# A change to a kernel

A Trainium2 kernel in raw Bass for eight cores. Each change is traced through the code before it is run; then its result is given, and at the end why.

## The inputs

From the reference program:

~~~python
D_MODEL = 1024
BATCH = 1
SEQ = 1024
DEPTH = 1
CHUNK = 64
PLE_DIM = 256
EPS = 1e-6
A_HEADS = 8
A_HEAD_DIM = 64
A_WIDTH = A_HEADS * A_HEAD_DIM
A_LOOKBACK = 8
A_BAND = A_LOOKBACK + 1
REL_CLIP = 128
N_REL = 2 * REL_CLIP + 1
B_HEADS = 4
B_KEY_DIM = 128
B_VAL_DIM = 128
B_QK_WIDTH = B_HEADS * B_KEY_DIM
B_V_WIDTH = B_HEADS * B_VAL_DIM
CONV_WIDTH = 4
B_CONV_CH = 2 * B_QK_WIDTH + B_V_WIDTH
D_FF = ((8 * D_MODEL // 3 + 255) // 256) * 256
N_BRANCH = 2
SPLIT_A = 3 * A_WIDTH
SPLIT_CONV = SPLIT_A + B_CONV_CH
SPLIT_Z = SPLIT_CONV + B_V_WIDTH
SPLIT_BETA = SPLIT_Z + B_HEADS
SPLIT_DECAY = SPLIT_BETA + B_HEADS
D_IN = SPLIT_DECAY + N_BRANCH * D_MODEL
kernel_name = "hybrid_chunked_attn_gated_deltanet_block"
_drawn_inputs = setup_inputs
def setup_inputs(seed: int = 0) -> dict:
    key = jax.random.key(seed)
    ks = jax.random.split(key, 24)
    f32 = jnp.float32
    def nrm(k, shape, scale):
        return jax.random.normal(k, shape, f32) * scale
    def gain(k, shape):
        return 1.0 + 0.1 * jax.random.normal(k, shape, f32)
    x = jax.random.normal(ks[0], (BATCH, SEQ, D_MODEL), f32)
    p = jax.random.normal(ks[1], (DEPTH, BATCH, SEQ, PLE_DIM), f32)
    g_mix = gain(ks[2], (DEPTH, D_MODEL))
    w_in = nrm(ks[3], (DEPTH, D_MODEL, D_IN), D_MODEL ** -0.5)
    conv_w = nrm(ks[4], (DEPTH, CONV_WIDTH, B_CONV_CH), CONV_WIDTH ** -0.5)
    a_log = jnp.log(jax.random.uniform(ks[5], (DEPTH, B_HEADS), f32, 1.0, 16.0))
    dt = jnp.exp(jax.random.uniform(ks[6], (DEPTH, B_HEADS), f32,
                                    np.log(1e-3), np.log(1e-1)))
    dt_bias = dt + jnp.log(-jnp.expm1(-dt))
    rel_bias = nrm(ks[7], (DEPTH, A_HEADS, N_REL), 0.1)
    w_onorm = gain(ks[8], (DEPTH, B_VAL_DIM))
    w_branch_a = nrm(ks[9], (DEPTH, A_WIDTH, D_MODEL), A_WIDTH ** -0.5)
    w_branch_b = nrm(ks[10], (DEPTH, B_V_WIDTH, D_MODEL), B_V_WIDTH ** -0.5)
    w_out = nrm(ks[11], (DEPTH, D_MODEL, D_MODEL), D_MODEL ** -0.5)
    g_ffn = gain(ks[12], (DEPTH, D_MODEL))
    w_gate_up = nrm(ks[13], (DEPTH, D_MODEL, 2 * D_FF), D_MODEL ** -0.5)
    w_down = nrm(ks[14], (DEPTH, D_FF, D_MODEL), D_FF ** -0.5)
    g_ple = gain(ks[15], (DEPTH, D_MODEL))
    w_ple_gate = nrm(ks[16], (DEPTH, D_MODEL, D_MODEL), D_MODEL ** -0.5)
    w_ple_proj = nrm(ks[17], (DEPTH, PLE_DIM, D_MODEL), PLE_DIM ** -0.5)
    g_final = gain(ks[18], (D_MODEL,))
    return {"x": x, "p": p, "g_mix": g_mix, "w_in": w_in, "conv_w": conv_w,
            "a_log": a_log, "dt_bias": dt_bias, "rel_bias": rel_bias, "w_onorm": w_onorm,
            "w_branch_a": w_branch_a, "w_branch_b": w_branch_b, "w_out": w_out,
            "g_ffn": g_ffn, "w_gate_up": w_gate_up, "w_down": w_down,
            "g_ple": g_ple, "w_ple_gate": w_ple_gate, "w_ple_proj": w_ple_proj,
            "g_final": g_final}
def setup_inputs(seed=0):
    import zlib
    import numpy as np
    out = dict(_drawn_inputs(seed))
    spreads = {}
    factors = {'rel_bias': 8.0, 'g_ple': 3.601}
    for name, (base, spread) in spreads.items():
        noise = np.random.default_rng([zlib.crc32(name.encode()), seed]).standard_normal(out[name].shape)
        drawn = base * np.exp(spread * noise) if base else spread * noise
        out[name] = __import__('jax').numpy.asarray(drawn.astype(out[name].dtype))
    for name, factor in factors.items():
        out[name] = (out[name] * factor).astype(out[name].dtype)
    return out
~~~

## The kernel

This version passes the check below. Parts that the changes do not touch are left out, as marked.

~~~python
import numpy as np
import concourse.bass as bass
from concourse import mybir
from contextlib import ExitStack
CORES, P, D = 8, 128, 1024
S = 1024
KT = D // P
HALF = KT // 2
TILES = S // P
OWN = S - P
A_HEADS, A_DIM, LOOKBACK, REL_CLIP, CHUNK = 8, 64, 8, 128, 64
PAIRS = A_HEADS // 2
WINDOW = 5 * P
OLD = S - WINDOW
HALFW = WINDOW // 2
VALUE_TILES = WINDOW // P
BANK = 512
B_HEADS, B_DIM, CONV = 4, 128, 4
FEATS = 2 * B_HEADS
Q_COLS = P + 4
SUB = 32
ROUNDS = TILES // 2
MATS = TILES * B_HEADS
D_FF = 2816
GROUP = 256
GROUPS = D_FF // GROUP
EPS = 1e-6
NEG = -1e30
C_IDENT, C_ONES, C_CUM, C_MASK, C_ONORM, C_FOLD = 0, P, 2 * P, 3 * P, 4 * P, 5 * P
N_CONST = C_FOLD + 8
P_GMIX, P_CONV = 0, KT
P_ALOG = P_CONV + 12 * CONV
P_DTB = P_ALOG + B_HEADS
P_EPS = P_DTB + B_HEADS
P_G8 = P_EPS + 4
N_PARAM = P_G8 + 8 * KT
THIRDS = ((0, OLD), (OLD, OLD + HALFW), (OLD + HALFW, S))
class Job:
    def __init__(self, kind, pieces, tokens=None, feature=None):
        self.kind, self.pieces, self.tokens, self.feature = kind, pieces, tokens, feature
        self.width = BANK if tokens is None else tokens[1] - tokens[0]
OWN_ORDER = (("conv_q", 0), ("key", 0), ("conv_q", 1), ("key", 1), ("query", 0), ("conv_q", 2), ("key", 2), ("query", 1),
# ... lines 43 to 45 left out
    def held(kind, feature, spans):
        nonlocal n
        for span in spans:
            jobs.append(Job(kind, [(n, k, k) for k in range(KT)], span, feature))
        n += 1
# ... lines 51 to 66 left out
JOBS, N_EARLY = early_jobs()
Z_JOB = next(j for j, job in enumerate(JOBS) if job.kind == "z")
FIRST_MID = JOBS[Z_JOB].pieces[0][0]
def late_jobs(first):
    jobs, order, n = {}, [], first
    def stream(name, start, end):
        nonlocal n
        jobs.setdefault(name, Job("tokens", [])).pieces.extend((n + (k - start) // 2, k % 2, k) for k in range(start, end))
        order.append((name, start, end))
        n += (end - start) // 2
    def halves(names):
        for part in range(2):
            for name in names:
                stream(name, part * HALF, (part + 1) * HALF)
# ... lines 81 to 96 left out
LATE, LATE_ORDER, N_BLOCKS = late_jobs(N_EARLY)
FIRST_LATE = LATE[("out", 0)].pieces[0][0]
N_WIDE = FIRST_MID
JOB_MARK, BLOCK_MARK, MARKED = {}, {}, set()
_count = 0
VALUE_JOBS = [j for j, job in enumerate(JOBS) if job.kind == "value"]
# ... lines 103 to 106 left out
def job_of(name):
    return LATE[name] if isinstance(name, tuple) else JOBS[name]
# ... lines 109 to 119 left out
EARLY_RAW, WIDE_RAW, EARLY_W, MID_W, LATE_W = 2, 1 + TILES, 3, 4, 5
OLD_W = EARLY_W + MID_W + LATE_W
FIRST_OLD = 2 * B_HEADS
RAW = EARLY_RAW + WIDE_RAW
MORE_AT = tuple(FIRST_LATE + n for n in (4,5,6,9,10,16))
RAW_SLOT = [n % EARLY_RAW if n < N_WIDE else (n - N_WIDE + EARLY_RAW) % RAW for n in range(MORE_AT[0])]
# ... lines 126 to 129 left out
def raw_slot(n):
    return RAW_SLOT[n]
def w_slot(n):
    if n < FIRST_OLD:
        return n % EARLY_W
    if n < FIRST_MID:
        return (2, 0, OLD_W, 1)[(n - FIRST_OLD) % (EARLY_W + 1)]
    if n < FIRST_LATE:
        turn = (n - FIRST_MID) % (MID_W + EARLY_W)
        return EARLY_W + turn if turn < MID_W else (turn - MID_W + 2) % EARLY_W
    turn = (n - FIRST_LATE) % (EARLY_W + LATE_W)
    if turn < LATE_W:
        return EARLY_W + MID_W + turn
    return (w_slot(FIRST_LATE - EARLY_W) + turn - LATE_W) % EARLY_W
def before(slot_of, n):
    users = [m for m in range(n) if slot_of(m) == slot_of(n)]
    return (users[-1] if users else None), len(users)
def weights_before(n):
    last = before(w_slot, n)[0]
    if w_slot(n) == OLD_W and last is None:
        return FIRST_OLD - 1
    if last is None and n >= FIRST_LATE:
        s = w_slot(n) - EARLY_W - MID_W
        return max(m for m in range(FIRST_LATE) if w_slot(m) - EARLY_W in (max(s - 1, 0), min(s, MID_W - 1)))
    if last is None and n >= FIRST_MID:
        return max(job.pieces[-1][0] for job in JOBS if job.kind in ("key", "value"))
    return last
RAW_BEFORE = [before(raw_slot, n) for n in range(N_BLOCKS)]
W_BEFORE = [weights_before(n) for n in range(N_BLOCKS)]
LAST_OLD = max(j for j, job in enumerate(JOBS) if job.tokens is not None and job.tokens[0] < OLD)
FIRST_IN_OLD = next(n for n in range(N_BLOCKS) if w_slot(n) == OLD_W)
def mark_before(n):
    return JOB_MARK[LAST_OLD] if n == FIRST_IN_OLD else BLOCK_MARK[W_BEFORE[n]]
def makeable(b):
    n = 0
    while n + 1 < N_BLOCKS and (W_BEFORE[n + 1] is None or W_BEFORE[n + 1] <= b):
        n += 1
    return n
FIRST_JOBS = 3
ATTENTION_SLOTS = A_HEADS + 2
# ... lines 170 to 187 left out
PIECES = steps_of_pieces()
ATTENTION0 = len(PIECES) - ATTENTION_SLOTS
ENDED = [[j for j, i in pieces if i == KT - 1] for pieces in PIECES]
_begun = [max((JOBS[j].pieces[i][0] for j, i in pieces), default=0) for pieces in PIECES]
BEGUN = [max(_begun[:n + 1]) for n in range(len(PIECES))]
CONV_JOBS = [j for j, job in enumerate(JOBS) if job.kind == "conv"]
LAST_THIRD = {JOBS[j].feature: n for n, j in enumerate(CONV_JOBS) if JOBS[j].tokens[1] == S}
CONV_FEATURES = [JOBS[j].feature for j, job in enumerate(JOBS)
                 if job.kind == "conv_q" or job.kind == "conv" and job.tokens[1] == S]
def bank_number(j):
    if j <= VALUE_JOBS[-1]:
        return (0, 4, 1, 5, 6)[JOBS[j].feature] if j in VALUE_JOBS else j % 4
    return (j - VALUE_JOBS[-1] - 1) % 2
ON_BANK_BEFORE = [max((m for m in range(j) if bank_number(m) == bank_number(j)), default=None) for j in range(len(JOBS))]
EMPTIED_BY_ACT = [job.kind in ("value", "z", "gate") for job in JOBS]
EMPTIED = [sum(1 for m in range(j + 1) if EMPTIED_BY_ACT[m] == EMPTIED_BY_ACT[j]) for j in range(len(JOBS))]
def end_of(j):
    return next((n for n, js in enumerate(ENDED) if j in js), -1)
HEAD_STEPS = (4, 6, 9, 12)
INVERSE0 = 15
SOLVES_AT = {15: 1, 16: 3, 17: 3, 18: 3, 19: 3, 20: 3, 21: 3, 22: 3, 23: 3, 24: 3, 25: 2}
TAPS_AT = {2: 31, 3: 37}
SILUS_AT = (24, 24, 39, 40)
# ... lines 211 to 214 left out
    def put(step, name, n=0):
        at.setdefault(step, []).append((name, n))
# ... lines 217 to 277 left out
STAGES = stages()
SILU_ORDER = []
# ... lines 280 to 282 left out
SILUS_OF_V = max(SILU_ORDER.index(f) for f in range(B_HEADS)) + 1
def count_before(name, step, place):
    return sum(1 for n in range(step + 1) for at, (what, _) in enumerate(STAGES[n])
               if what == name and (n < step or at < place))
WIDE_STEP = ATTENTION0 - 7
WEIGHTS_BY = []
# ... lines 289 to 294 left out
def weights_by(step):
    return WEIGHTS_BY[step] if step >= 0 else EARLY_W - 1
def raw_order():
    def freed(n):
        if n < N_WIDE:
            return next(s for s in range(len(PIECES)) if weights_by(s - 1) >= n - EARLY_RAW)
        t = n - N_WIDE - 1
        return LEVELS0 + 8 if t < 0 else RECURSION0 + 3 * t + (0 if t else 2)
    first = N_WIDE + WIDE_RAW
    return sorted(range(EARLY_RAW, first), key=lambda n: (freed(n), n)) + list(range(first, N_BLOCKS))
RAW_ORDER = raw_order()
def hybrid_block(nc, x_t, x_own, p_t, blocks, consts_d, params_d, gains_d, bias_d, out_d, gc_rows):
    f32, f32r = mybir.dt.float32, mybir.dt.float32r
    ALU, ACT, AX = mybir.AluOpType, mybir.ActivationFunctionType, mybir.AxisListType
    ctx = ExitStack()
    with ctx:
        BASE, K = 16512, 1024
        PAD = CONV - 1
        def at(name, shape, dt, offset):
            return nc.alloc_sbuf_tensor_at(name, shape, dt, offset=BASE + int(offset) + (64 if offset >= 104 * K else 0))
# ... lines 315 to 318 left out
        SQUARES_BY_DVE = (2, 5)
        SQUARE_SUMS = ((0, 1, 2), (2, 3, 3), (0, 2, 3), (4, 5, 4), (6, 7, 6))
# ... lines 321 to 331 left out
        qb = at("qb", [P, B_HEADS, P], f32, 20 * K)
        gcb = [at(f"gcb{n}", [P, TILES, P], f32, (114 + 4 * n) * K) for n in range(2)]
        dec7 = at("dec7", [P, B_HEADS, P], f32, 122 * K)
        squared = at("squared", [P, TILES, P], f32, 124 * K)
# ... lines 336 to 338 left out
        Y = at("Y", [P, SUB, SUB], f32, 118 * K)
# ... lines 340 to 342 left out
        ROUND = 2 * B_HEADS
# ... lines 344 to 346 left out
        def four(name, offset):
            return at(name, [P, B_HEADS, P], f32, offset * K)
# ... lines 349 to 359 left out
        mT = [at(f"mT{n}", [P, KT, P], f32r, (108 + 4 * n) * K) for n in range(2)]
        x_res = at("x_res", [P, D], f32, 18 * K)
        prod = [at(f"prod{n}", [P, BANK], f32, (96 + 2 * n) * K) for n in range(2)]
        merged = at("merged", [P, D], f32, 118 * K)
        out_sb = at("out_sb", [P, D], f32, 118 * K)
        hT = [at(f"hT{n}", [P, KT, P], f32r, (96 + 4 * n) * K) for n in range(2)]
        junk = at("junk", [P, D], f32, 104 * K)
        gains = [at(f"gain{n}", [P, D], f32, o * K) for n, o in enumerate((144, 0, 4))]
        xg = at("xg", [P, D], f32, 140 * K)
        sig = [at(f"sig{n}", [P, BANK], f32, (144 + 2 * n) * K) for n in range(2)]
        hidT = [[at(f"hidT{g}{n}", [P, 2, P], f32r, (148 + 2 * g + n) * K) for n in range(2)] for g in range(2)]
        hid = [at(f"hid{n}", [P, GROUP], f32, (156 + n) * K) for n in range(2)]
        sil = [at(f"sil{n}", [P, GROUP], f32, (158 + n) * K) for n in range(2)]
        p_raw = at("p_raw", [P, 2, P], f32, 160 * K)
        pT_ple = [at(f"pT_ple{n}", [P, 2, P], f32r, (161 + n) * K) for n in range(2)]
        consts = at("consts", [P, N_CONST], f32, 164 * K)
        off = [164 * K + 4 * N_CONST]
        def tiny(name, n):
            off[0] += (n * 4 + 31) // 32 * 32
            return at(name, [P, n], f32, off[0] - (n * 4 + 31) // 32 * 32)
        params = tiny("params", N_PARAM)
        gates8 = tiny("gates8", TILES * 8)
        (sp_a, sp_b, beta, g_log, neg_gc, gam, ngam, kds, g_end, gdiff, gc_sb, lb, c_b, c_w, c_k, ss, ln_ss, rk, rinv
         ) = (tiny(n, MATS) for n in
              "sp_a sp_b beta g_log neg_gc gam ngam kds g_end gdiff gc_sb lb c_b c_w c_k ss ln_ss rk rinv".split())
        rate, ssq, ln_q, rq, gam_q, sso, ln_o, ro = (tiny(n, 4) for n in "rate ssq ln_q rq gam_q sso ln_o ro".split())
        nmax, row_sum, r_sum = tiny("nmax", 2), tiny("row_sum", 4), tiny("r_sum", 2)
        rstd_tok, neg_own = tiny("rstd_tok", 40), tiny("neg_own", 8)
        ssx, ss_eps, ln_x, rstd_x = tiny("ssx", 8), tiny("ss_eps", 4), tiny("ln_x", 4), tiny("rstd_x", 4)
        assert off[0] <= 171 * K
        raw = [at(f"raw{s}", [P, 1024], f32, (171 + 4 * s) * K) for s in range(EARLY_RAW)]
        raw += [at(f"raw{EARLY_RAW + s}", [P, 1024], f32, (60 + 4 * s if s else 203) * K) for s in range(WIDE_RAW)]
        raw += [at(f"raw{RAW + s}", [P, 1024], f32, o * K) for s, o in enumerate((128, 132, 136, 8, 12, 124))]
        w_early = [[at(f"w{s}_{n}", [P, 1024], f32r, (179 + 8 * s + 4 * n) * K) for n in range(2)] for s in range(EARLY_W)]
        w_old = [at(f"wo{n}", [P, 1024], f32r, 4 * n * K) for n in range(2)]
        w_late = [[at(f"wl{s}_{n}", [P, 1024], f32r, (24 + 20 * n + 4 * s) * K) for n in range(2)] for s in range(LATE_W)]
        def w_part(n, a):
            s = w_slot(n)
            if s < EARLY_W:
                return w_early[s][a][:, :]
            if s < EARLY_W + MID_W:
                s -= EARLY_W
                return h_new[:, a, 2 * s:2 * s + 2, 0:BANK]
            if s == OLD_W:
                return w_old[a][:, :]
            return w_late[s - EARLY_W - MID_W][a][:, :]
        def w_columns(n, a, part):
            w = w_part(n, a)
            return w[:, part, :] if EARLY_W <= w_slot(n) < EARLY_W + MID_W else w[:, part * BANK:(part + 1) * BANK]
        def raw_block(n):
            r = raw[raw_slot(n)][:, :]
            return r.rearrange("p (k n) -> p k n", k=2) if EARLY_W <= w_slot(n) < EARLY_W + MID_W else r
        ident = consts[:, C_IDENT:C_IDENT + P]
        ones = consts[:, C_ONES:C_ONES + P]
        cum = consts[:, C_CUM:C_CUM + P]
        decay_mask = consts[:, C_MASK:C_MASK + P]
        onorm = consts[:, C_ONORM:C_ONORM + P]
        fold = consts[0:16, C_FOLD:C_FOLD + 8]
        eps_col = params[:, P_EPS:P_EPS + 1]
        acc2 = ctx.enter_context(nc.psum_tensor("acc2", [P, 2 * BANK], f32))
        pair_a = ctx.enter_context(nc.psum_tensor("pair_a", [P, 2 * BANK], f32))
        one2 = ctx.enter_context(nc.psum_tensor("one2", [P, 2 * BANK], f32))
        pair_b = ctx.enter_context(nc.psum_tensor("pair_b", [P, 2 * BANK], f32))
        acc = [acc2[:, n * BANK:(n + 1) * BANK] for n in range(2)]
        one = [one2[:, n * BANK:(n + 1) * BANK] for n in range(2)]
        banks = [*acc, pair_a[:, 0:BANK], pair_a[:, BANK:2 * BANK], *one, pair_b[:, BANK:2 * BANK]]
        def by_head(bank):
            return bank.rearrange("p (h i) -> p h i", i=P)
        def blocks_of(bank, n):
            return bank.rearrange("p (m i) -> p m i", i=n)
        tok_ps, kk_ps = by_head(one2[:, :]), by_head(pair_b[:, :])
        turn_ps, state_ps = by_head(one[0]), by_head(one[1])
        kq_ps, q_ps = by_head(pair_b[:, 0:BANK]), by_head(pair_b[:, BANK:2 * BANK])
        n32_ps = [blocks_of(pair_a[:, n * BANK:n * BANK + BANK // 2], SUB) for n in range(2)]
        u32_ps = [blocks_of(pair_a[:, n * BANK + BANK // 2:(n + 1) * BANK], SUB) for n in range(2)]
        n64_ps = u64_ps = blocks_of(pair_b[:, 0:BANK], 64)
        def sem(name):
            return ctx.enter_context(nc.semaphore(name))
        def sems(names):
            return [sem(n) for n in names.split()]
        params_loaded, consts_loaded, own_loaded, p_loaded, out_stored = sems(
            "params_loaded consts_loaded own_loaded p_loaded out_stored")
        x_loaded = [sem(f"x_loaded{k}") for k in range(KT)]
        raw_loaded = [sem(f"raw_loaded{s}") for s in range(RAW + len(MORE_AT))]
        mask_loaded = [sem(f"mask_loaded{s}") for s in range(2)]
        gain_loaded = [sem(f"gain_loaded{n}") for n in range(3)]
        gcb_loaded = [sem(f"gcb_loaded{s}") for s in range(2)]
        bias_loaded = [sem(f"bias_loaded{n}") for n in range(A_HEADS // 2)]
        gc_stored = sem("gc_stored")
        hi_made, lo_made, multiplied, emptied_dve, emptied_act = sems(
            "hi_made lo_made multiplied emptied_dve emptied_act")
        h_hi_made, h_lo_made, sq_act, sq_added, sum_ready, rstd_made, rows_made, cols_ready, cols_read = sems(
            "h_hi_made h_lo_made sq_act sq_added sum_ready rstd_made rows_made cols_ready cols_read")
        wg_zeroed, wg_hi, wg_made, g8_ready = sems("wg_zeroed wg_hi wg_made g8_ready")
        rate_made, decay_in, decay_ln, g_made, gc_ready, gc_read, gct_ready, gct_made, gc_done, gdiff_made = sems(
            "rate_made decay_in decay_ln g_made gc_ready gc_read gct_ready gct_made gc_done gdiff_made")
        tap_made, conv_made, silu_made = sems("tap_made conv_made silu_made")
        tok_ready, kk_ready, squares_made, ss_made, r_made, cb_made, dec_made, kdec_made, aT_made, diag_made, ck_made = sems(
            "tok_ready kk_ready squares_made ss_made r_made cb_made dec_made kdec_made aT_made diag_made ck_made")
        tt_made, inv_made, spread_made, spread_pool, t64_made, n32_ready, ns32_made, u32_ready, t32_made, n64_ready, ns64_made, u64_ready, tt_final = sems(
            "tt_made inv_made spread_made spread_pool t64_made n32_ready ns32_made u32_ready t32_made n64_ready ns64_made u64_ready tt_final")
        v_ready, vtok_made, ks_ready, R_made, tr_ready, w_made, ds_ready, kept_made, state_made = sems(
            "v_ready vtok_made ks_ready R_made tr_ready w_made ds_ready kept_made state_made")
        kq_ready, q_made, pT_made, qs_ready, oq_made, gamq_made, o_made, o_inv_made, o_normed, yb_made = sems(
            "kq_ready q_made pT_made qs_ready oq_made gamq_made o_made o_inv_made o_normed yb_made")
        sc_ready, sc_read, max_made, pr_made, prT_ready, prT_made, oa_ready, ya_made = sems(
            "sc_ready sc_read max_made pr_made prT_ready prT_made oa_ready ya_made")
        yT_ready, yT_hi, yT_lo, merged_made, mT_ready, mT_hi, mT_lo = sems(
            "yT_ready yT_hi yT_lo merged_made mT_ready mT_hi mT_lo")
        x_made, x_sq, xg_made, hT_ready, hT_hi, hT_lo, rstdx_made = sems(
            "x_made x_sq xg_made hT_ready hT_hi hT_lo rstdx_made")
        sil_made, hid_made, hidT_ready, hidT_hi, hidT_lo, p_hi, p_lo, sig_made, out_act, out_dve, merge_read, gate_made, z_made, quarter_ready = sems(
            "sil_made hid_made hidT_ready hidT_hi hidT_lo p_hi p_lo sig_made out_act out_dve merge_read gate_made z_made quarter_ready")
        def lo_wait(eng, n):
            eng.wait_ge(lo_made, n + 1)
        def make_hi(act, n):
            act.wait_ge(raw_loaded[raw_slot(n)], 16 * (RAW_BEFORE[n][1] + 1))
            if W_BEFORE[n] is not None:
                act.wait_ge(multiplied, mark_before(n))
            nc.scalar.activation(w_part(n, 0), raw_block(n), ACT.Copy).then_inc(hi_made, 1)
        def make_lo(dve, n):
            dve.wait_ge(hi_made, n + 1)
            nc.vector.tensor_tensor(w_part(n, 1), raw_block(n), w_part(n, 0).bitcast(f32), ALU.subtract).then_inc(lo_made, 1)
        class Ahead:
            def __init__(self, make):
                self.make, self.next = make, 0
            def to(self, last):
                while self.next <= min(last, N_BLOCKS - 1):
                    self.make(self.next)
                    self.next += 1
        def bank_of(j):
            return banks[bank_number(j)]
        def job_done(eng, name):
            eng.wait_ge(multiplied, JOB_MARK[name])
        def emptied(eng, j):
            eng.wait_ge(emptied_act if EMPTIED_BY_ACT[j] else emptied_dve, EMPTIED[j])
        def last_block(name, end=None):
            return LATE[name].pieces[-1 if end is None else end - 1][0]
        def lead(g):
            return (2, 2, 1)[g] if g < 3 else 4
        def tile_of(t):
            return slice(t * P, (t + 1) * P)
        def window(tokens):
            return slice(tokens[0] - OLD, tokens[1] - OLD)
        def half_of(c):
            return slice(c * BANK, (c + 1) * BANK)
        def col(a, t, h):
            return a[:, t * B_HEADS + h:t * B_HEADS + h + 1]
        def cols(a, t):
            return a[:, t * B_HEADS:(t + 1) * B_HEADS].unsqueeze(2).to_broadcast([P, B_HEADS, P])
        def of_head(a, h):
            return a[:, :].rearrange("p (t h) -> p h t", h=B_HEADS)[:, h, :]
        def mats(r):
            return slice(ROUND * r, ROUND * (r + 1))
        def quarter(n):
            return slice(SUB * n, SUB * (n + 1))
        def tap(f, w):
            return params[:, P_CONV + CONV * f + w:P_CONV + CONV * f + w + 1]
        def moved(buf, s):
            return buf[:, PAD - s:PAD - s + S].rearrange("p (t i) -> p t i", i=P)
        LOWER, UPPER = slice(0, 64), slice(64, P)
        block = ctx.enter_context(nc.Block())
        @block.sync
        def _(sp):
            sp.dma_start(params[:, :], params_d).then_inc(params_loaded, 16)
            sp.dma_start(raw[0][:, :], blocks[0]).then_inc(raw_loaded[0], 16)
            for k in range(KT):
                sp.dma_start(x_sb[:, k, :], x_t[k]).then_inc(x_loaded[k], 16)
            sp.dma_start(raw[1][:, :], blocks[1]).then_inc(raw_loaded[1], 16)
            sp.dma_start(consts[:, :], consts_d).then_inc(consts_loaded, 16)
            for n in RAW_ORDER:
                last = RAW_BEFORE[n][0]
                if n in MORE_AT:
                    s = MORE_AT.index(n)
                    if s == 5:
                        sp.wait_ge(yT_ready, 2)
                    else:
                        sp.wait_ge(sc_read, (4, 4, 5, A_HEADS, A_HEADS)[s])
                elif last is None:
                    t = n - N_WIDE - 1
                    if t < 0:
                        sp.wait_ge(spread_made, 1)
                        sp.wait_ge(spread_pool, ROUNDS - 1)
                    elif t == 0:
                        sp.wait_ge(tr_ready, 1)
                    else:
                        sp.wait_ge(R_made, t)
                    if t == TILES - 1:
                        sp.wait_ge(kq_ready, 1)
                else:
                    lo_wait(sp, last)
                sp.dma_start(raw[raw_slot(n)][:, :], blocks[n]).then_inc(raw_loaded[raw_slot(n)], 16)
            for c, made in ((0, out_act), (1, out_dve)):
                sp.wait_ge(made, 1)
                sp.dma_start(out_d[:, half_of(c)], out_sb[:, half_of(c)]).then_inc(out_stored, 16)
            sp.wait_ge(out_stored, 32)
        @block.gpsimd
        def _(pool):
            g = nc.gpsimd
            masks = consts_d[:, C_MASK:C_MASK + P].unsqueeze(1).to_broadcast([P, TILES, P])
            def load_gc(h):
                src = gc_rows.rearrange("(t h) i -> h t i", h=B_HEADS)[h].unsqueeze(0).to_broadcast([P, TILES, P])
                pool.dma_start(gcb[h % 2][:, :, :], masks).then_inc(mask_loaded[h % 2], 16)
                pool.wait_ge(mask_loaded[h % 2], 16 * (h // 2 + 1))
                pool.dma_start(gcb[h % 2][:, :, :], src, accum_op=ALU.add).then_inc(gcb_loaded[h % 2], 16)
            for step in range(ATTENTION0):
                for name, n in STAGES[step]:
                    if name == "gc":
                        pool.wait_ge(gc_stored, 16)
                        pool.wait_ge(consts_loaded, 16)
                        load_gc(0)
                        load_gc(1)
                    if name == "diag" and n < B_HEADS - 1:
                        pool.wait_ge(aT_made, n + 1)
                        if n + 2 < B_HEADS:
                            load_gc(n + 2)
                        for q in range(4):
                            g.tensor_copy(Lc[quarter(q), n::B_HEADS, :], aT_all[quarter(q), n::B_HEADS, quarter(q)])
                        pool.drain().then_inc(diag_made, 1)
                    if name == "spread":
                        if n == 0:
                            pool.wait_ge(tt_made, 1)
                            for T in T64:
                                g.memset(T[quarter(0), :, quarter(1)], 0.0)
                            pool.drain()
                        if n == 0:
                            pool.wait_ge(inv_made, 1)
                        else:
                            for q in range(4):
                                g.tensor_scalar(aT_all[quarter(q), mats(n), quarter(q)], TTc[quarter(q), mats(n), :], -1.0,
                                                None, ALU.mult)
                            pool.drain().then_inc(spread_pool, 1)
                        if n >= 2:
                            pool.wait_ge(n64_ready, n - 1)
                        g.tensor_copy(T64[n % 2][quarter(0), :, quarter(0)], Tc[quarter(0), mats(n), :])
                        g.tensor_copy(T64[n % 2][quarter(1), :, quarter(1)], Tc[quarter(1), mats(n), :])
                        pool.drain().then_inc(t64_made, 1)
        @block.scalar
        def _(act):
            A = nc.scalar.activation
            loaded = [None]
            def table(name):
                if loaded[0] != name:
                    nc.scalar.preload_act_table_set(name)
                    loaded[0] = name
            def log_exp():
                table("natural_log_exp_and_others")
            ahead = Ahead(lambda n: make_hi(act, n))
            def square_sums(src, scratch, sums):
                for h in range(B_HEADS):
                    A(scratch[:, h, :], src[:, h, :], ACT.Square, accum_out=sums[:, h:h + 1])
                act.drain()
            log_exp()
            act.wait_ge(params_loaded, 16)
            A(rate[:, :], params[:, P_ALOG:P_ALOG + B_HEADS], ACT.Exp).then_inc(rate_made, 1)
            act.wait_ge(wg_zeroed, 1)
            A(wg[:, :, 0:8], params[:, P_G8:].rearrange("p (k c) -> p k c", c=8), ACT.Copy).then_inc(wg_hi, 1)
            def square(k):
                A(sq[k][:, :], x_sb[:, k, :], ACT.Square).then_inc(sq_act, 1)
            ahead.to(0)
            for k in range(KT):
                act.wait_ge(x_loaded[k], 16)
                gain = params[:, P_GMIX + k:P_GMIX + k + 1]
                A(h_old[0][:, k, :], x_sb[:, k, 0:OLD], ACT.Copy, scale=gain).then_inc(h_hi_made, 1)
                A(h_new[:, 0, k, :], x_sb[:, k, OLD:S], ACT.Copy, scale=gain).then_inc(h_hi_made, 1)
                if k not in SQUARES_BY_DVE:
                    square(k)
            ahead.to(EARLY_W - 1)
            act.wait_ge(sum_ready, 1)
            A(rstd[:, :], pair_b[:, :], ACT.Ln, bias=eps_col, scale=1.0 / D)
            act.drain()
            A(rstd[:, :], rstd[:, :], ACT.Exp, scale=-0.5).then_inc(rstd_made, 1)
            def silu(f):
                act.wait_ge(conv_made, CONV_FEATURES.index(f) + 1)
                table("silu_and_others")
                dst = kvb[:, :, f, :] if f < FEATS else qb[:, f - FEATS, :]
                A(dst, dst, ACT.Silu).then_inc(silu_made, 1)
            def empty(j):
                job_done(act, j)
                c = JOBS[j].feature
                if JOBS[j].kind == "value":
                    A(va_tok[:, c, :], bank_of(j), ACT.Copy, scale=rstd_tok[:, 8 * c:8 * c + 1]).then_inc(emptied_act, 1)
                elif c == 0:
                    log_exp()
                    A(z_sb[:, :], bank_of(j), ACT.Copy, scale=rstd_tok[:, 32:33])
                    A(z_unit[:, :], bank_of(j), ACT.Exp, scale=neg_own[:, 0:1]).then_inc(emptied_act, 1)
                else:
                    A(gate_sb[:, half_of(c - 1)], bank_of(j), ACT.Copy, scale=rstd_tok[:, 32:33]
                      ).then_inc(emptied_act, 1)
            def ended_before(step):
                if step:
                    return ENDED[step - 1]
                return range(FIRST_JOBS)
            for step in range(ATTENTION0):
                for j in ended_before(step):
                    if j in VALUE_JOBS[:3]:
                        empty(j)
                for name, n in STAGES[step]:
                    if name == "tap":
                        emptied(act, CONV_JOBS[LAST_THIRD[n] - 1])
                        A(kvb[:, 0:5, n, :], moved(convin[n % 2], 0)[:, 0:5, :], ACT.Copy, scale=tap(n, CONV - 1)
                          ).then_inc(tap_made, 1)
                    if name == "tap_end":
                        emptied(act, CONV_JOBS[LAST_THIRD[n]])
                        A(kvb[:, 5:, n, :], moved(convin[n % 2], 0)[:, 5:, :], ACT.Copy, scale=tap(n, CONV - 1)
                          ).then_inc(tap_made, 1)
                    if name == "silu":
                        silu(n)
                    if name == "decay":
                        log_exp()
                        act.wait_ge(decay_in, 1)
                        both = gates8[:, :].rearrange("p (t c) -> p t c", c=8)
                        A(sp_a[:, :].rearrange("p (t c) -> p t c", c=4), both[:, :, 0:4], ACT.Exp, scale=-1.0)
                        A(sp_b[:, :].rearrange("p (t c) -> p t c", c=4), both[:, :, 4:8], ACT.Exp, scale=-1.0)
                        act.drain()
                        A(lb[:, :], sp_a[:, :], ACT.Ln, bias=1.0)
                        A(sp_b[:, :], sp_b[:, :], ACT.Ln, bias=1.0).then_inc(decay_ln, 1)
                    if name == "cum":
                        log_exp()
                        act.wait_ge(gc_ready, 1)
                        A(gc_sb[:, :], one[1][:, 0:MATS], ACT.Copy).then_inc(gc_read, 1)
                        A(neg_gc[:, :], one[1][:, 0:MATS], ACT.Copy, scale=-1.0)
                        A(gam[:, :], one[1][:, 0:MATS], ACT.Exp).then_inc(gc_read, 1)
                        A(g_end[:, :], one[1][:, MATS:2 * MATS], ACT.Exp).then_inc(gc_read, 1)
                    if name == "gc":
                        act.wait_ge(gct_ready, 1)
                        A(gc_t[:, :], pair_b[0:MATS, 0:P], ACT.Copy).then_inc(gct_made, 1)
                        act.wait_ge(gct_made, 1)
                        act.dma_start(gc_rows, gc_t[:, :]).then_inc(gc_stored, 16)
                        log_exp()
                        act.wait_ge(gdiff_made, 1)
                        A(kds[:, :], gdiff[:, :], ACT.Exp).then_inc(gc_done, 1)
                    if name == "tok":
                        act.wait_ge(tok_ready, n + 1)
                        A(squared[:, :, :], tok_ps, ACT.Square).then_inc(squares_made, 1)
                    if name == "norm":
                        log_exp()
                        act.wait_ge(ss_made, n + 1)
                        A(of_head(ln_ss, n), of_head(ss, n), ACT.Ln, bias=eps_col)
                        act.drain()
                        A(of_head(rk, n), of_head(ln_ss, n), ACT.Exp, scale=-0.5)
                        A(of_head(rinv, n), of_head(ln_ss, n), ACT.Exp, scale=0.5).then_inc(r_made, 1)
                    if name == "prep":
                        log_exp()
                        act.wait_ge(gcb_loaded[n % 2], 16 * (n // 2 + 1))
                        act.wait_ge(cb_made, n + 1)
                        own = TILES - 1
                        A(dec7[:, n, :], gcb[n % 2][:, own, :], ACT.Exp, bias=col(neg_gc, own, n))
                        for t in range(TILES):
                            last = A(gcb[n % 2][:, t, :], gcb[n % 2][:, t, :], ACT.Exp, bias=col(c_b, t, n))
                        last.then_inc(dec_made, 1)
                    if name == "spread" and n == 0:
                        act.wait_ge(tt_made, 1)
                        for q in range(4):
                            last = A(aT_all[quarter(q), mats(n), quarter(q)], TTc[quarter(q), mats(n), :], ACT.Copy, scale=-1.0)
                        last.then_inc(spread_made, 1)
                    if name == "diag" and n == B_HEADS - 1:
                        act.wait_ge(aT_made, B_HEADS)
                        for q in range(4):
                            last = A(Lc[quarter(q), n::B_HEADS, :], aT_all[quarter(q), n::B_HEADS, quarter(q)], ACT.Copy)
                        last.then_inc(diag_made, 1)
                        act.wait_ge(ck_made, 1)
                        for t in range(TILES):
                            last = A(kdec_all[:, n, t, :], tok_ps[:, t, :], ACT.Copy, scale=col(c_k, t, n))
                        last.then_inc(kdec_made, 1)
                    if name == "n32":
                        act.wait_ge(n32_ready, n + 1)
                        A(Ns32[quarter(1), :, :], n32_ps[0][quarter(1), :, :], ACT.Copy)
                        A(Ns32[quarter(3), :, :], n32_ps[1][quarter(3), :, :], ACT.Copy).then_inc(ns32_made, 1)
                    if name == "u32":
                        act.wait_ge(u32_ready, n + 1)
                        A(aT_all[quarter(0), mats(n), quarter(1)], u32_ps[0][quarter(0), :, :], ACT.Copy)
                        A(T64[n % 2][quarter(1), :, quarter(0)], u32_ps[0][quarter(1), :, :], ACT.Copy, scale=-1.0)
                        A(aT_all[quarter(2), mats(n), quarter(3)], u32_ps[1][quarter(2), :, :], ACT.Copy
                          ).then_inc(t32_made, 1)
                    if name == "n64":
                        act.wait_ge(n64_ready, n + 1)
                        A(Ns64[UPPER, :, :], n64_ps[UPPER, :, :], ACT.Copy).then_inc(ns64_made, 1)
                    if name == "u64":
                        act.wait_ge(u64_ready, n + 1)
                        A(aT_all[LOWER, mats(n), UPPER], u64_ps[LOWER, :, :], ACT.Copy).then_inc(tt_final, 1)
                    if name == "vtok":
                        act.wait_ge(v_ready, n + 1)
                        for h in range(B_HEADS):
                            last = A(kvb[:, n, h, :], turn_ps[:, h, :], ACT.Copy, scale=col(rinv, n, h))
                        last.then_inc(vtok_made, 1)
                    if name == "tr" and 1 <= n < TILES - 1:
                        act.wait_ge(state_made, n)
                        for h in range(B_HEADS):
                            last = A(kept[:, h, :], state[:, h, :], ACT.Copy, scale=col(g_end, n, h))
                        last.then_inc(kept_made, 1)
                    if name == "kq":
                        act.wait_ge(kq_ready, 1)
                        log_exp()
                        square_sums(q_ps, oq, ssq)
                        A(ln_q[:, :], ssq[:, :], ACT.Ln, bias=eps_col)
                        act.drain()
                        A(rq[:, :], ln_q[:, :], ACT.Exp, scale=-0.5).then_inc(q_made, 1)
                    if name == "qs":
                        act.wait_ge(qs_ready, 1)
                        act.wait_ge(gamq_made, 1)
                        for h in range(B_HEADS):
                            last = A(oq[:, h, :], kq_ps[:, h, :], ACT.Copy, scale=gam_q[:, h:h + 1])
                        last.then_inc(oq_made, 1)
                    if name == "bias":
                        act.wait_ge(tr_ready, (3, 5, TILES, TILES)[n])
                        if n == A_HEADS // 2 - 1:
                            act.wait_ge(ds_ready, TILES - 1)
                        two = slice(2 * n, 2 * n + 2)
                        act.dma_start(bias[:, two, :], bias_d[:, two, :]).then_inc(bias_loaded[n], 16)
                    if name == "osum":
                        act.wait_ge(o_made, 1)
                        log_exp()
                        square_sums(o_sb, oq, sso)
                        A(ln_o[:, :], sso[:, :], ACT.Ln, bias=eps_col, scale=1.0 / B_DIM)
                        act.drain()
                        A(ro[:, :], ln_o[:, :], ACT.Exp, scale=-0.5).then_inc(o_inv_made, 1)
                ahead.to(weights_by(step))
                for j in ended_before(step - 1) if step else ():
                    if JOBS[j].kind == "conv_q":
# ... lines 780 to 823 left out
            def round_half(dst, c, src, ready, count, made):
                act.wait_ge(ready, count)
                A(dst[:, 4 * c:4 * c + 4, :], by_head(src), ACT.Copy).then_inc(made, 1)
# ... lines 827 to 833 left out
            def squares(n, c):
                log_exp()
                act.wait_ge(x_made, 2 * n + c + 1)
                A(junk[:, half_of(c)], x_res[:, half_of(c)], ACT.Square, accum_out=ssx[:, 2 * n + c:2 * n + c + 1])
                act.drain()
                if c == 0:
                    A(ss_eps[:, n:n + 1], ssx[:, 2 * n:2 * n + 1], ACT.Identity, bias=eps_col, scale=1.0 / D)
                    act.drain()
            def own_rstd(n):
                A(ln_x[:, n:n + 1], ssx[:, 2 * n + 1:2 * n + 2], ACT.Ln, bias=ss_eps[:, n:n + 1], scale=1.0 / D)
                act.drain()
                A(rstd_x[:, n:n + 1], ln_x[:, n:n + 1], ACT.Exp, scale=-0.5).then_inc(rstdx_made, 1)
# ... lines 846 to 883 left out
            def quarter_of(q):
                return slice(BANK + q * GROUP, BANK + (q + 1) * GROUP)
# ... lines 886 to 911 left out
        def _(dve):
            V = nc.vector
# ... lines 914 to 921 left out
            def add_squares(n):
                a, b, by_act = SQUARE_SUMS[n]
                dve.drain()
                dve.wait_ge(sq_act, by_act)
                TTs(sq[a][:, :], sq[a][:, :], sq[b][:, :], ALU.add).then_inc(sq_added, 1)
# ... lines 927 to 940 left out
            def taps(buf, f):
                dst = kvb[:, :, f, :]
                dve.drain()
                dve.wait_ge(tap_made, 2 * (LAST_THIRD[f] // 3) + 2)
                for s in range(1, CONV):
                    if s > 1:
                        dve.drain()
                    last = STT(dst, moved(buf, s), tap(f, CONV - 1 - s), dst, ALU.mult, ALU.add)
                return last
            def taps_of_query(dst, src, f):
                dve.drain()
                last = TS(dst, src[:, Q_COLS - P:], tap(f, CONV - 1), None, ALU.mult)
                for s in range(1, CONV):
                    dve.drain()
                    last = STT(dst, src[:, Q_COLS - P - s:Q_COLS - s], tap(f, CONV - 1 - s), dst, ALU.mult, ALU.add)
                return last
# ... lines 957 to 978 left out
            def finish_query(j):
                f = JOBS[j].feature
                dve.drain()
                TTs(cq[:, :], cq[:, :], rstd[:, S - Q_COLS:S], ALU.mult)
                taps_of_query(qb[:, f - FEATS, :], cq[:, :], f).then_inc(conv_made, 1)
            dve.wait_ge(rstd_made, 1)
            for buf in convin:
                V.memset(buf[:, 0:PAD], 0.0)
# ... lines 987 to 991 left out
            def biased(h):
                dve.wait_ge(sc_ready, h + 1)
                dve.wait_ge(bias_loaded[h // 2], 16)
                if h >= 2:
                    dve.wait_ge(pr_made, h - 1)
                STT(sc[h % 2][:, :], pair_a[:, 0:WINDOW], A_DIM ** -0.5, bias[:, h, :], ALU.mult, ALU.add
                    ).then_inc(sc_read, 1)
                dve.drain()
                V.tensor_reduce(nmax[:, h % 2:h % 2 + 1], sc[h % 2][:, :], AX.X, ALU.max, negate=True).then_inc(max_made, 1)
# ... lines 1001 to 1003 left out
            for step in range(ATTENTION0):
                if step < RECURSION0:
                    ahead.to(weights_by(step - 1))
                for name, n in STAGES[step]:
# ... lines 1008 to 1052 left out
                    if name == "prep":
                        dve.wait_ge(dec_made, n + 1)
                        dve.wait_ge(kk_ready, n + 1)
                        TTs(aT_all[:, n::B_HEADS, :], kk_ps, gcb[n % 2][:, :, :], ALU.mult).then_inc(aT_made, 1)
                    if name == "inv":
                        dve.wait_ge(diag_made, B_HEADS)
# ... lines 1059 to 1121 left out
            def gated_b(c):
                job_done(dve, ("branch_b", c))
                dve.wait_ge(gate_made, c + 1)
                TTs(prod[c][:, :], acc[c][:, :], gate_sb[:, half_of(2 + c)], ALU.mult).then_inc(merge_read, 1)
# ... lines 1126 to 1149 left out
            def lo_half(dst, c, src, rounded, count, made):
                dve.wait_ge(rounded, count)
                TTs(dst[1][:, 4 * c:4 * c + 4, :], by_head(src), dst[0][:, 4 * c:4 * c + 4, :].bitcast(f32),
                    ALU.subtract).then_inc(made, 1)
# ... lines 1154 to 1168 left out
            def residual(c, src, gain):
                TTs(x_res[:, half_of(c)], x_res[:, half_of(c)], src, ALU.add).then_inc(x_made, 1)
                if gain is not None:
                    dve.drain()
                    TTs(xg[:, half_of(c)], x_res[:, half_of(c)], gains[gain][:, half_of(c)], ALU.mult
                        ).then_inc(xg_made, 1)
# ... lines 1175 to 1215 left out
            def add_gated(cols_of, gate, made):
                dve.wait_ge(sig_made, made)
                job_done(dve, ("proj", 0 if made == 1 else 1))
                TTs(gate, gate, pair_a[:, cols_of], ALU.mult)
                dve.drain()
                TTs(x_res[:, cols_of], x_res[:, cols_of], gate, ALU.add).then_inc(x_made, 1)
# ... lines 1222 to 1234 left out
        def _(pe):
            mm, tr = nc.tensor.matmul, nc.tensor.transpose
            PASSES = ((0, 0), (0, 1), (1, 0))
            def marked(last, name, i):
                if (name, i) in MARKED:
                    last.then_inc(multiplied, 1)
            FIRST_LO = PASSES[1:]
# ... lines 1242 to 1271 left out
            def gates(k, a):
                first, end = k + a == 0, k == KT - 1 and a == 1
                mm(one2[:, 0:OLD], wg[:, k, :], h_old[a][:, k, :], start=first, stop=False)
                mm(one2[:, OLD:BANK], wg[:, k, :], h_new[:, a, k, 0:BANK - OLD], start=False, stop=end)
                return mm(one2[:, BANK:S], wg[:, k, :], h_new[:, a, k, BANK - OLD:], start=first, stop=end)
# ... lines 1277 to 1297 left out
            def heads(out, left, right, ready):
                for h in range(B_HEADS):
                    last = mm(out[:, h, :], left(h), right(h), start=True, stop=True)
                last.then_inc(ready, 1)
            def key(t):
                return lambda h: kvb[:, t, B_HEADS + h, :]
            last_query = max(j for j, job in enumerate(JOBS) if job.kind == "query")
            def scores(h):
                if h == 0:
                    emptied(pe, last_query)
                    pe.wait_ge(tt_final, ROUNDS)
                else:
                    pe.wait_ge(sc_read, h)
                rows = slice(A_DIM * (h % 2), A_DIM * (h % 2 + 1))
                for a, e in ((0, BANK), (BANK, WINDOW)):
                    last = mm(pair_a[:, a:e], qa[rows, h // 2, :], ka[rows, h // 2, a:e], start=True, stop=True)
                last.then_inc(sc_ready, 1)
            for step in range(ATTENTION0):
                for place, (name, n) in enumerate(STAGES[step]):
                    if name == "cols":
                        pe.wait_ge(consts_loaded, 16)
                        pe.wait_ge(rows_made, 1)
                        for t in range(TILES):
# ... lines 1321 to 1436 left out
            def stream(name, x, out, start=0, end=None, begins=True, ends=True):
                pieces = LATE[name].pieces
                for i in range(len(pieces))[start:end]:
                    n, part, k = pieces[i]
                    if i == start or pieces[i - 1][0] != n:
                        lo_wait(pe, n)
                    for a, b in PASSES:
                        last = mm(out, x[a][:, k, :], w_columns(n, b, part), start=(begins and i == 0 and a + b == 0),
                                  stop=(ends and i == len(pieces) - 1 and a == 1))
                    marked(last, name, i)
            def turn_half(out, src, ready):
                for n in range(4):
                    last = tr(out[:, tile_of(n)], src[:, tile_of(n)], ident)
                last.then_inc(ready, 1)
# ... lines 1451 to 1514 left out
            def turn_hidden(v):
                pe.wait_ge(hid_made, v + 1)
                if v >= 2:
                    pe.wait_ge(hidT_lo, v - 1)
                for n in range(2):
                    last = tr(one[v % 2][:, tile_of(n)], hid[v % 2][:, tile_of(n)], ident)
                last.then_inc(hidT_ready, 1)
# ... lines 1522 to 1544 left out
            def ple_quarter(q, start, end):
                for i in range(start, end):
                    n, part, k = pieces[i]
                    if q == 0 and part == 0:
                        lo_wait(pe, n)
                    w = [w_columns(n, b, part)[:, q * GROUP:(q + 1) * GROUP] for b in range(2)]
                    for a, b in PASSES:
                        last = mm(quarters[q], hT[a][:, k, :], w[b], start=(i == 0 and a + b == 0),
                                  stop=(i == KT - 1 and a == 1))
                    if q == 1:
                        marked(last, ("ple", 1), i)
                return last
# ... lines 1557 to 1564 left out
def constants():
    c = np.zeros((P, N_CONST), np.float32)
    j, i = np.arange(P)[:, None], np.arange(P)[None, :]
    c[:, C_IDENT:C_IDENT + P] = j == i
    c[:, C_ONES:C_ONES + P] = 1.0
    c[:, C_CUM:C_CUM + P] = j <= i
    c[:, C_MASK:C_MASK + P] = np.where(j <= i, 0.0, NEG)
    c[:, C_FOLD:] = (j < 16) & (j % 8 == i[:, :8])
    return c
def held(w):
    k, n = w.shape[0] // P, w.shape[1] // P
    return w.reshape(k, P, n, P).transpose(2, 1, 0, 3).reshape(n, P, k * P)
def streamed(w):
    k, n = w.shape[0] // (2 * P), w.shape[1] // BANK
    return w.reshape(k, 2, P, n, BANK).transpose(3, 0, 2, 1, 4).reshape(n, k, P, 2 * BANK)
def kernel(**inputs):
# ... lines 1581 to 1634 left out
    aps = [nc.dram_tensor(n, v.shape, mybir.dt.float32, kind="ExternalInput").ap() for n, v in maps[0].items()]
    aps.append(nc.dram_tensor("out", (P, D), mybir.dt.float32, kind="ExternalOutput").ap())
    aps.append(nc.dram_tensor("gc_rows", (TILES * B_HEADS, P), mybir.dt.float32, kind="Internal").ap())
# ... lines 1638 to 1641 left out
~~~

## The check

Each version is built for the chip and then run in the instruction-level simulator with its race detector on. The run must end, and the outputs must be finite and agree with the reference within bounds. A version can fail by a data race, a semaphore race, a deadlock, NaN or inf, wrong values, a read of memory that it has not written, or a refusal by the build. The simulator fills memory that was never written with NaN and refuses most reads of bytes that still belong to an earlier tile.

## Change 1, to the kernel above

~~~diff
--- before.py
+++ after.py
@@ -557,25 +557,29 @@
         def _(pool):
             g = nc.gpsimd
             masks = consts_d[:, C_MASK:C_MASK + P].unsqueeze(1).to_broadcast([P, TILES, P])
-            def load_gc(h):
+            def load_mask(h):
+                pool.dma_start(gcb[h % 2][:, :, :], masks).then_inc(mask_loaded[h % 2], 16)
+            def add_gc(h):
                 src = gc_rows.rearrange("(t h) i -> h t i", h=B_HEADS)[h].unsqueeze(0).to_broadcast([P, TILES, P])
-                pool.dma_start(gcb[h % 2][:, :, :], masks).then_inc(mask_loaded[h % 2], 16)
                 pool.wait_ge(mask_loaded[h % 2], 16 * (h // 2 + 1))
                 pool.dma_start(gcb[h % 2][:, :, :], src, accum_op=ALU.add).then_inc(gcb_loaded[h % 2], 16)
             for step in range(ATTENTION0):
                 for name, n in STAGES[step]:
                     if name == "gc":
+                        load_mask(0)
+                        load_mask(1)
                         pool.wait_ge(gc_stored, 16)
-                        pool.wait_ge(consts_loaded, 16)
-                        load_gc(0)
-                        load_gc(1)
+                        add_gc(0)
+                        add_gc(1)
                     if name == "diag" and n < B_HEADS - 1:
                         pool.wait_ge(aT_made, n + 1)
                         if n + 2 < B_HEADS:
-                            load_gc(n + 2)
+                            load_mask(n + 2)
                         for q in range(4):
                             g.tensor_copy(Lc[quarter(q), n::B_HEADS, :], aT_all[quarter(q), n::B_HEADS, quarter(q)])
                         pool.drain().then_inc(diag_made, 1)
+                        if n + 2 < B_HEADS:
+                            add_gc(n + 2)
                     if name == "spread":
                         if n == 0:
                             pool.wait_ge(tt_made, 1)
~~~

### Trace

1. The diff, in order.
   - Hunk a splits `load_gc(h)` into `load_mask(h)` (plain DMA of `masks` into `gcb[h % 2]`, increments `mask_loaded[h % 2]`) and `add_gc(h)` (waits on `mask_loaded`, accumulating DMA of `gc_rows`, increments `gcb_loaded[h % 2]`).
   - Hunk b, stage "gc": both mask loads come before `pool.wait_ge(gc_stored, 16)`, and `pool.wait_ge(consts_loaded, 16)` is gone.
   - Hunk c, stage "diag": `load_mask(n + 2)` sits before the four `Lc` copies and `add_gc(n + 2)` after the drain.

2. Is the removed `consts_loaded` wait needed for the mask source? `masks = consts_d[:, C_MASK:C_MASK + P]...` reads the DRAM input, not the SBUF tensor `consts`. The input is in place from the start, and SP only reads it too. The source is safe.

3. Mask and accumulate on one buffer. For h=0 the mask DMA raises `mask_loaded[0]` to 16, and `add_gc(0)` waits for 16*(0//2+1)=16. For h=1, `mask_loaded[1]` is likewise 16. For h=2 the wait is 32, for h=3 also 32. The Trainium skill (DMA page) says an accumulating DMA must wait for the full completion count of an earlier DMA on the same bytes. Each add has that wait, and the wide spacing between the two mask DMAs of one slot leaves no shared count. ACT's "prep" wait `gcb_loaded[n % 2]` at 16*(n//2+1) gives 16, 16, 32, 32, as before.

4. The source `gc_rows`: ACT stores it with `act.dma_start(gc_rows, gc_t[:, :]).then_inc(gc_stored, 16)`. `add_gc(0)` and `add_gc(1)` stand behind `wait_ge(gc_stored, 16)`, and the later adds follow on the same sequencer. No stale rows are read.

5. Reuse of a slot in "diag". At n=0 Pool waits for `aT_made` 1. DVE raises it from the multiply that reads `gcb[0]`, after `dec_made` 1, which ACT raises on the last of its exponentials in place. `dec7[:, n, :]` reads `gcb` earlier on the same strict-FIFO ACT queue. Hence `load_mask(2)` overwrites `gcb[0]` only after its users. At n=1 the same holds for `gcb[1]` with `aT_made` 2. At n=2, `n + 2 < B_HEADS` is false and neither call is made.

6. Can putting `add_gc(n + 2)` after `pool.drain().then_inc(diag_made, 1)` close a cycle? Between the calls there are four copies and a drain, none waiting on ACT's prep of head n+2. `mask_loaded` depends only on the DMA. ACT's prep of head 2 waits a little longer for `gcb_loaded[0]` = 32, but Pool's path to it has no wait on that prep. No deadlock arises. `Lc` and `gcb` hold different data in this stage, and the mask DMA does not alter the copied `aT_all`, provided the unseen offsets keep them apart as they did while the old DMA pair ran beside these copies: the same two transfers were in flight then.

7. Next, the destination of the first masks. `gcb[n]` is placed at (114 + 4n) KiB, with 8*128*4 = 4096 bytes each, so the two cover 114 to 122 KiB of the map. What precedes `load_mask(0)` on Pool? Pool acts only on "gc", "diag" and "spread"; its code before the loop has no wait. "diag" and "spread" need matrices made from `gcb`, so "gc" is the first stage Pool handles. The step number delays nothing, because the Python loop emits no instruction for steps without a Pool stage. Both mask DMAs therefore issue at the start of the kernel, beside SP's loads of `x_sb`.

8. The old wait had a second role. `gc_stored` comes after `gct_made`, hence after the cumulative sums, the decay, the gate projections, the norm's reciprocal roots and every rounding of x that they need. So it proved that the early tenants of 114 to 122 KiB were finished. With it moved below the masks, is that range vacant from the start?

9. The allocations of `x_sb`, `sq`, `convin` and `aT_all` are left out, so the tenant cannot be read directly. The printed lines bound it. `w_old` at 0 takes over after the last old-token job, and `w_late` at 24 + 20n KiB matches `h_new` with two 20 KiB planes, so roughly 0 to 64 KiB appears to be the rounded x. The wide raw slots at 64 to 96 KiB are freed tile by tile by the recursion, which matches `kvb` (8*8*128*4 = 32 KiB). Constants begin at 164 KiB.

10. In the opening phase `x_sb` needs 8*1024*4 = 32 KiB and the eight-index `sq` up to another 32 KiB. Both are live together: ACT runs `A(sq[k][:, :], x_sb[:, k, :], ACT.Square)`. At most one fits over the not yet begun `kvb`. The other has to lie mainly in the 68 KiB from 96 to 164 KiB, which also holds some of the attention operands and the attention values. A 32 KiB block there avoids 114 to 122 KiB only if it starts at 122 or above, squeezing the long-lived tensors. An early tenant is thus very likely, though not printed.

11. What would meet it? SP's `x_loaded[k]` DMA writes, ACT's reads or square writes, DVE's sums, or `convin` traffic have no edge to a Pool-queue DMA issued at the start. The skill's DMA page says nothing orders DMAs across the engines except a completion semaphore, and none is waited on here. This would be two unordered accesses to the same bytes; wrong sums or masked x would follow only as a later symptom.

12. Weighing: the semaphore counts, the accumulate order, the `gc_rows` read and the slot reuse all close. The initial masks are left with no wait at all, in a heavily overlaid SBUF map whose early occupants were previously cleared by `gc_stored`. The forecast is a data race on 114 to 122 KiB during the x and squares phase; the remaining doubt is the unprinted offsets.

Verdict before the run: it fails with a data race (chance of passing: 11 in 100).

### Result

The version failed with a data race.

~~~text
RaceCondition: Single-core race (core 0)
WRITE(sq4_57) without proper synchronization with prior op WRITE(gcb0_74) that updates mask_loaded0 to 16, but this WRITE only waited on mask_loaded0 >= 0. The prior op is SDMA packets on SWDGE queue 0 (qPoolDynamic) engines 0,1,2,3,4,5,6,7,8,9,10,11,12,13,14,15 (#0 on engine 0).
Prior Instruction I-505 :  PL DMACopy out=[dt.float32@gcb0_74_set:[[1024, 128], [128, 8], [1, 128]]] in=[dt.float32@consts_set+384:[[648, 128], [0, 8], [1, 128]]] queue=qPoolDynamic mode=Copy oob_is_err=True cce_op=AluOpType.bypass single_packet=False ant_dge_precooked=False  update:S[mask_loaded0]+=16
Current Instruction I-597 : ACT Activation out=[dt.float32@sq4_57_set:[[1024, 128], [1, 1024]]] in=[dt.float32@x_sb_52_set+4096:[[8192, 128], [1, 1024]], 0, 1, 0] func=ActivationFunctionType.Square  update:S[sq_act]++1
~~~

## Trying a fix

Steps 7, 8 and 11 found this fault. I-505 is `load_mask(0)`, writing `gcb0` and updating `mask_loaded0` to 16; I-597 is ACT's `Square` for k = 4, writing overlaid `sq4` with no wait on it. `load_mask(1)` has the same gap. `gct_made` supplies the missing order before `gc_stored`.

~~~diff
--- before.py
+++ after.py
@@ -567,4 +567,5 @@
                 for name, n in STAGES[step]:
                     if name == "gc":
+                        pool.wait_ge(gct_made, 1)
                         load_mask(0)
                         load_mask(1)
~~~

ACT itself waits for `gct_made` 1 directly before issuing the `gc_rows` store, so Pool inherits the order over earlier tenants that `gc_stored` gave, apart from the store itself. Both masks can still load beside that store, and no cycle forms, since ACT needs no mask to reach `gct_made`. The remaining risk is the unprinted place of `gc_t`: if it lies under either `gcb` buffer, the store's read would race. That seems unlikely for so small a tensor. Chance of passing: 86 in 100.

The patched version passed the check.

The run confirms that the wait on `gct_made` closes the reported race and that `gc_t` brought none in its place; the patched version was not run on a chip. It cures the fault but orders more than the reported write needs: the early start beside the decay and cumulative-sum work is given up, leaving an overlap with the `gc_rows` store. A wait on `rstd_made`, which ACT raises after its last `square(k)`, would come earlier and still order the reported write. Whether it would cover every other early tenant of 114 to 122 KiB rests on lines left out. Hunk c was not run alone.

## Why change 1 failed

A DMA that reuses overlaid bytes which another engine's instructions or DMAs use must stand behind a completion that follows their last earlier access; its place in the stage list gives no such order. Before the change, `gc_stored` and `consts_loaded` stood ahead of the masks, and `gc_stored` comes after `gct_made`, for which ACT waits before it issues the store, hence after the squares.

A chip could be harmed as well, since by the code nothing ordered the two writers: a late mask would put 0 or -1e30 into the squares, and a late square would corrupt the mask.

The trace in hindsight. Step 7 decided it: the masks issue at the start with no wait. Steps 8 and 10 then supplied an early tenant by inference, since the offsets of `sq` and `x_sb` are left out; the run settled that doubt. Step 4's `gc_rows` order and step 5's slot reuse hold. Step 3's "wide spacing between the two mask DMAs of one slot" is no reason by itself, but its conclusion holds: Pool waits for `mask_loaded` 16 in the first `add_gc` on the slot before it issues the slot's second mask DMA. Step 6 is false where it says that "the same two transfers were in flight then": the old `load_gc` waited for `mask_loaded` before it issued the accumulating DMA, so only that second transfer could be in flight beside the `Lc` copies. Now the mask DMA runs beside them and the accumulating DMA is issued after the drain. Both transfers write the same `gcb` buffer, so the bytes to keep apart from the copies are unchanged. Step 6 also leaned on unseen offsets of `Lc` and `aT_all`; the patched version keeps that hunk c order, and no fault showed there.

To carry over. When a DMA into an overlaid SBUF buffer is hoisted above a wait, list the earlier tenants of its bytes and find which remaining wait on that queue proves their last access, because the removed position may have been the only one.
